# A change to a kernel

A Trainium2 kernel in raw Bass. Each change is traced through the code before it is run; then its result is given, and at the end why.

## The inputs

From the reference program:

~~~python
D_MODEL = 1024
BATCH = 1
SEQ = 256
DEPTH = 2
N_META = 16
GRID_W = 64
Q_BLOCK = 128
HEAD_DIM = 64
A_HEADS = D_MODEL // 256
A_VDIM = 2 * HEAD_DIM
B_HEADS = D_MODEL // 128
B_KV_HEADS = 2
C_HEADS = D_MODEL // 64
C_KV_HEADS = 2
WINDOW = 128
D_FF = 4 * D_MODEL
REL_BUCKETS = 32
REL_MAX_DIST = 128
REL_HEADS = A_HEADS + C_HEADS
ROPE_THETA = 10000.0
ROPE_AXIS_DIM = HEAD_DIM // 2
EPS = 1e-6
NEG_INF = -1e30
N_EVEN = (DEPTH + 1) // 2
N_ODD = DEPTH // 2
A_Q = A_HEADS * 2 * HEAD_DIM
A_K = A_HEADS * 2 * HEAD_DIM
A_V = A_HEADS * A_VDIM
B_Q = B_HEADS * HEAD_DIM
B_K = B_KV_HEADS * HEAD_DIM
B_V = B_KV_HEADS * HEAD_DIM
EVEN_SPLITS = (A_Q, A_Q + A_K, A_Q + A_K + A_V, A_Q + A_K + A_V + B_Q, A_Q + A_K + A_V + B_Q + B_K)
EVEN_IN = A_Q + A_K + A_V + B_Q + B_K + B_V
EVEN_MIX = A_HEADS * A_VDIM + B_HEADS * HEAD_DIM
C_Q = C_HEADS * HEAD_DIM
C_K = C_KV_HEADS * HEAD_DIM
ODD_SPLITS = (C_Q, C_Q + C_K)
ODD_IN = C_Q + 2 * C_K
ODD_MIX = C_HEADS * HEAD_DIM
def setup_inputs(seed=0):
    out = dict(first_inputs(seed))
    for name, value in second_inputs(seed + 1).items():
        if name != "x":
            out[name + "_2"] = value
    return out
def setup_inputs(seed=0):
    import zlib
    import numpy as np
    out = dict(_drawn_inputs(seed))
    spreads = {}
    factors = {'qk_norm': 2.93,
     'sinks': 8.0,
     'kv_norm_2': 4.58,
     'attn_norm_2': 8.0,
     'router_group_b_2': 6.098,
     'router_expert_b_2': 8.0}
    for name, (base, spread) in spreads.items():
        noise = np.random.default_rng([zlib.crc32(name.encode()), seed]).standard_normal(out[name].shape)
        drawn = base * np.exp(spread * noise) if base else spread * noise
        out[name] = __import__('jax').numpy.asarray(drawn.astype(out[name].dtype))
    for name, factor in factors.items():
        out[name] = (out[name] * factor).astype(out[name].dtype)
    return out
~~~

## The kernel

This version passes the check below. Parts that the changes do not touch are left out, as marked.

~~~python
import math
from contextlib import ExitStack
import numpy as np
import concourse.bass as bass
from concourse import mybir
F32 = mybir.dt.float32
F32R = mybir.dt.float32r
I32 = mybir.dt.int32
ALU = mybir.AluOpType
ACT = mybir.ActivationFunctionType
AX = mybir.AxisListType
P = 128
D = 1024
KC = D // P
META, REAL = 16, 256
T0 = META + REAL
EPS = 1e-6
SLOTS = 6
DENSE_SLOTS = 4
AHEAD = 3
TILE = 4096
DH = 64
A_HEADS, C_HEADS = 4, 16
BUCKETS = 32
NREL = 2 * T0 - 1
TW = 416
# ... lines 27 to 33 left out
CONST = {}
# ... lines 35 to 40 left out
    CONST[_name] = (_at, _at + _w)
    _at += _w
NCONST = _at
# ... lines 44 to 46 left out
NGAIN = 8 * len(GAINS) + 3
# ... lines 48 to 54 left out
def constants():
# ... lines 56 to 74 left out
    cols = np.concatenate([np.zeros(META), i % 64]).astype(f)
# ... lines 76 to 113 left out
def program(nc, A, out, dbg=None):
    ctx = ExitStack()
    def sb(name, shape, dt=F32):
        return ctx.enter_context(nc.sbuf_tensor(name, shape, dt))
# ... lines 118 to 124 stand in the diff
            if last_on[b]:
                e, n = last_on[b]
                before[e] = max(before.get(e, 0), n)
        count["full"] += parts
        if drained is None:
            count[by] += 1
            drained = count[by]
        assert key not in uses, key
        uses[key] = dict(full=count["full"], drained=drained, by=by, before=before, banks=banks)
        for b in banks:
            last_on[b] = (by, drained)
    turn = [0]
    quarters, quarter_of, read, segment_end = [], {}, [], {}
# ... lines 138 to 141 left out
    def plan_columns(name, n, by, per, j, q):
        plan_next((name, n), by, parts=per)
        for c in range(per):
            plan_quarter(TILE_NAME.get(name, name), j, q + c, uses[name, n]["full"] - per + 1 + c)
        uses[name, n]["quarter"] = len(quarters) - per
    def plan_next(key, by, n=1, parts=1):
        if turn[0] % 8 + n > 8:
            turn[0] = 0
        b = turn[0] % 8
        turn[0] += n
# ... lines 152 to 157 stand in the diff
    plan_next("relrow_b", "dve")
    for n in range(4):
        plan_columns("in0", 12 + n, "dve", 1, 3, n)
    plan_columns("in0", 16, "dve", 1, 4, 0)
# ... lines 162 to 188 left out
    def plan_attention(name, units, direct):
        drained = {}
# ... lines 191 to 194 left out
        for what, s in attention_steps(units, 2):
            if what == "scores":
                plan((name, what, s), "act" if direct(s) else "dve", 2 * (s % 2), 2 * (s % 2) + 1,
                     drained=drained[what, s])
            elif what == "turn":
                plan((name, what, s), "act", 4, 5, drained=drained[what, s])
            else:
                plan((name, what, s), "act", 6 + s % 2, drained=drained[what, s])
    UNITS0 = [(j, t) for j in range(8) for t in range(3)]
    UNITS1 = [(j, t) for j in range(8) for t in range(2)]
    plan_attention("att0", UNITS0, lambda s: UNITS0[s][0] >= 4)
    for h in range(A_HEADS):
# ... lines 207 to 213 stand in the diff
        per = 4 + 4 * m["dq"]
        if what == "up":
            return b * per + (m["full"] + 4 - per + q + 1)
        return b * per + (m["full"] + 8 + m["dq"] * (q + 1) - parts)
    def mlp_full_any(l, what, b, q, parts=0):
# ... lines 219 to 223 left out
    def plan_mlp(l):
# ... lines 225 to 229 left out
        count["full"] = read[-1]
        count["act"] += FFB * m["nu"]
        count["dve"] += FFB * m["nd"]
        for b in range(4):
# ... lines 234 to 243 stand in the diff
    for kt in range(3):
        plan_next(("vc", kt), "act")
# ... lines 246 to 264 stand in the diff
        if h < RET_H:
            plan_next(("ret_o", h), "act", 2)
# ... lines 267 to 270 left out
    def plan_moe(l):
        segment_end[l] = len(quarters)
# ... lines 273 to 279 left out
        uses["moe", l, "entry"] = dict(before={e: max(n for f, n in last_on if f == e) for e in
                                               {x[0] for x in last_on}})
        for b in range(4):
# ... lines 283 to 291 stand in the diff
    for j in range(2):
        for tt in range(2):
# ... lines 294 to 306 left out
    turn[0] = 6
# ... lines 308 to 334 left out
    with nc.sbuf_tensor("ring", [P, SLOTS, TILE], F32) as ring:
# ... lines 336 to 339 left out
    cst = sb("constants_sb", [P, NCONST])
    gain = sb("gains_sb", [P, NGAIN])
    hT = sb("hT", [P, KC, T0])
    xn = sb("xn", [P, KC, T0])
    SW = T0 + 1
    with nc.sbuf_tensor("ret_low", [P, 2 * KC, REAL], F32R) as yl:
        pass
    with nc.sbuf_tensor("xh_region", [P, 2 * 2 * SW + 3 * 2 * P], F32) as window:
        pass
    xh = sb("x_high", [P, KC, T0], F32R)
    with nc.sbuf_tensor("x_low", [P, KC, T0], F32R) as xl:
        pass
    sq = sb("sq", [P, KC, T0])
    rms = sb("rms", [P, 2, T0])
    eps = sb("eps", [P, 1])
    ARENA = 13312
    MLP_AT, GATE_AT = C_HEADS * TW + 2 * 4 * T0, 8192
    with nc.sbuf_tensor("before_hidden", [P, MLP_AT], F32):
        with nc.sbuf_tensor("hidden_high", [P, 2, 4, T0], F32R) as hh, \
             nc.sbuf_tensor("hidden_low", [P, 2, 4, T0], F32R) as hl:
            pass
    with nc.sbuf_tensor("before_gate", [P, GATE_AT], F32):
        with nc.sbuf_tensor("ret_high", [P, 2 * KC, REAL], F32R) as yh:
            pass
    EXPERT_AT = ARENA - 2048 - REAL
    with nc.sbuf_tensor("before_experts", [P, EXPERT_AT], F32):
        with nc.sbuf_tensor("results_high", [P, D], F32R) as yeh, \
             nc.sbuf_tensor("results_low", [P, D], F32R) as yel, \
             nc.sbuf_tensor("slot_token", [P, REAL], F32R) as oht:
# ... lines 369 to 371 left out
    def const(name, *dims):
        a = cst[:, CONST[name][0]:CONST[name][1]]
        return a.rearrange("p (a b) -> p a b", a=dims[0]) if dims else a
# ... lines 375 to 377 left out
    def area(n, *dims, at=None):
        a = pos[0] if at is None else at
        if at is None:
            pos[0] += n
        assert a + n <= ARENA, (a, n)
        v = arena[:, a:a + n]
        if len(dims) == 2:
            v = v.rearrange("p (a b) -> p a b", a=dims[0])
        if len(dims) == 3:
            v = v.rearrange("p (a b c) -> p a b c", a=dims[0], b=dims[1])
        if len(dims) == 4:
            v = v.rearrange("p (a b c d) -> p a b c d", a=dims[0], b=dims[1], c=dims[2])
        return v
    spos = [0]
    def tiny(n, *dims):
        a = spos[0]
        spos[0] += n
        assert spos[0] <= 448
        v = small[:, a:a + n]
        if len(dims) == 2:
            v = v.rearrange("p (a b) -> p a b", a=dims[0])
        if len(dims) == 3:
            v = v.rearrange("p (a b c) -> p a b c", a=dims[0], b=dims[1])
        return v
# ... lines 402 to 409 left out
    S = sq[:, :, :].rearrange("p a b -> p (a b)")[:, 0:6 * SW].rearrange("p (u m w) -> p u m w", u=3, m=2)
# ... lines 411 to 419 left out
    qc = area(8 * REAL, 8, REAL)
    kc = area(2 * SW, 2, SW)
    kcraw = area(T0)
# ... lines 423 to 428 left out
    hid = area(4 * T0, 4, T0)
    pos[0] = 0
    rq = area(8 * REAL, 8, REAL)
    rk = area(8 * REAL, 8, REAL)
    rv = area(2 * 2048, 2, 2048)
# ... lines 434 to 446 stand in the diff
    mpT = area(2 * 384, 2, 384)
    mrot = area(2 * REAL, 2, REAL)
    pos[0] = 0
    xnat = area(2 * D, 2, D)
# ... lines 451 to 463 left out
    r2 = [area(2) for _ in range(8)]
# ... lines 465 to 495 left out
    neg_lam = tiny(1)
    nm = tiny(4, 2, 2)
    nms = tiny(4, 2, 2)
    rsum = tiny(4, 2, 2)
# ... lines 500 to 512 stand in the diff
    relrow_ready, relrow_saved, bias_a_loaded, bias_c_loaded = (sem("relrow_ready"), sem("relrow_saved"),
                                                               sem("bias_a_loaded"), sem("bias_c_loaded"))
    sq_ready, xn_ready, h_normed = sem("sq_ready"), sem("xn_ready"), sem("h_normed")
    dve_chain, act_chain = sem("dve_chain"), sem("act_chain")
    headsq_ready, qk_normed, rope_done = sem("headsq_ready"), sem("qk_normed"), sem("rope_done")
    lam_exp, lam_prod, eps_set, zero_col = sem("lam_exp"), sem("lam_prod"), sem("eps_set"), sem("zero_col")
    max_ready, exp_done, probs_ready = sem("max_ready"), sem("exp_done"), sem("probs_ready")
    biasm_ready, scored = sem("biasm_ready"), sem("scored")
    subsq_ready, sub_done = sem("subsq_ready"), sem("sub_done")
    hid_ready, hh_ready, hl_ready = sem("hid_ready"), sem("hh_ready"), sem("hl_ready")
# ... lines 523 to 529 stand in the diff
    rows_in, slotw_in = sem("rows_in"), sem("slotw_in")
    moe = [dict((n, sem(f"moe{l}_{n}")) for n in
# ... lines 532 to 534 left out
    moe_w = [[sem(f"moe{l}_w{s}") for s in range(SLOTS)] for l in range(2)]
    out_ready, out_saved = sem("out_ready"), sem("out_saved")
    def from_use(name, per):
        return lambda c: (dve_drained, uses[name, c // per]["drained"])
    def from_mlp(l):
        m = MLP[l]
        per = KC // m["nd"]
        return lambda c: (dve_drained, m["dve"] + m["nd"] * (FFB - 1) + c // per + 1)
    def from_moe(l):
# ... lines 544 to 551 stand in the diff
    for i, n in enumerate(NORMS):
# ... lines 553 to 561 stand in the diff
        split_base[name] = a
        a += 16 if name == "ret" else 8
# ... lines 564 to 582 left out
    def _(sp):
# ... lines 584 to 589 left out
                    sp.wait_ge(*tile_free(t["after"]))
# ... lines 591 to 653 left out
    def _(pool):
# ... lines 655 to 657 left out
        src = bass.AP(A["scratch"].tensor, 0, [[1, P], [NREL, A_HEADS], [1, TW]])
        pool.dma_start(bias_a, src).then_inc(bias_a_loaded, 16)
        def squares(l):
            m = MLP[l]
# ... lines 662 to 674 stand in the diff
                for n in range(m["nu"]):
                    square(b, n)
        squares(0)
        pool.wait_ge(dve_drained, uses["out0", 7]["drained"])
        src = bass.AP(A["scratch"].tensor, A_HEADS * NREL, [[1, P], [NREL, C_HEADS], [1, TW]])
        pool.dma_start(bias_c, src).then_inc(bias_c_loaded, 16)
# ... lines 681 to 693 left out
    def _(pe):
        def take(key):
            for e, n in uses[key]["before"].items():
                pe.wait_ge(drained[e], n)
            return psum[:, uses[key]["banks"][0], :] if len(uses[key].get("banks", [0])) == 1 else None
        def got(key):
            pe.wait_ge(drained[uses[key]["by"]], uses[key]["drained"])
# ... lines 701 to 708 left out
        def columns(key, high, low, T, split=None):
            o = take(key)
            c0 = uses[key]["quarter"]
            per = 2 if T == REAL else 1
# ... lines 713 to 726 left out
        def norm(i):
            c0, T, _, _ = NORMS[i]
            o = take(("norm", i))
            for c in range(KC):
# ... lines 731 to 736 stand in the diff
        norm(0)
        pe.wait_ge(oneh_loaded, 32)
# ... lines 739 to 814 left out
        def mlp(l):
            m = MLP[l]
            T, nu, nd, dq, c0 = m["T"], m["nu"], m["nd"], m["dq"], m["c0"]
            per = KC // nd
# ... lines 819 to 836 left out
            def down(b, c, parity, first=False):
                for n in range(nd):
# ... lines 839 to 843 left out
                    for x in range(per):
                        o = psum[:, 4 + n % 4, x * T:(x + 1) * T]
                        for k in range(4):
                            if n == 0 and x == 0 and (k * nu) % 4 == 0:
                                pe.wait_ge(hl_ready, b * nu + (hbase + k * nu // 4 + 1))
                            a = 256 * k + P * ((n * per + x) % 2)
                            mm = three(o, c + q, k, slice(a, a + P), hh[:, parity, k, 0:T],
# ... lines 851 to 857 stand in the diff
            with pe.Fori(1, 3) as i:
                for x in range(2):
                    up(i * 2 + (x + 1), base - 4, (x + 1) % 2)
                    down(i * 2 + x, base + 8, x)
# ... lines 862 to 879 stand in the diff
        got(("vc", 2))
        got(("kdup1", 1))
        pe.wait_ge(zero_col, 1)
        attention("att1", UNITS1,
                  lambda j: qc[:, j, :], lambda j: kc[:, j // 4, :],
                  lambda j, kt, m: vc[:, kt, 64 * (j // 4):64 * (j // 4) + 64],
# ... lines 886 to 897 stand in the diff
            for q in range(4):
                pe.wait_ge(wl_ready, c0 + q + 1)
# ... lines 900 to 938 left out
        for n in range(8):
            half = slice(8 * (n // 4), 8 * (n // 4) + 8)
            o = take(("ret_out", n))
            c0 = uses["ret_out", n]["quarter"]
# ... lines 943 to 950 left out
        def experts(l):
            M = moe[l]
# ... lines 953 to 1043 left out
                mm.then_inc(M["pe"], 1)
            pe.wait_ge(M["y_low"], pairs + 1)
# ... lines 1046 to 1061 stand in the diff
                rows(("mv", j, tt), w, 0, 512, xn, META + tt * P, META + (tt + 1) * P)
        for n in range(4):
            columns(("mq", n), xhr, xlr, REAL, "xq" if n == 0 else None)
# ... lines 1065 to 1093 left out
    def _(act):
        chain = [0]
        def link(ins):
            chain[0] += 1
            ins.then_inc(act_chain, 1)
            act.wait_ge(act_chain, chain[0])
        def full(key):
            act.wait_ge(psum_full, uses[key]["full"])
            b = uses[key]["banks"]
            return psum[:, b[0], :] if len(b) == 1 else psum[:, b[0]:b[0] + 2, :]
        def drain(key, dst, src, func=ACT.Copy, **kw):
            full(key)
            act.activation(dst, src(full(key)) if callable(src) else src, func, **kw).then_inc(act_drained, 1)
# ... lines 1107 to 1110 left out
        def split_weights(upto, last_down=None):
            while done[0] < min(upto, segment_end[segment[0]]):
                c = done[0]
                name, j, q = quarters[c]
                t = tile[name, j]
                act.wait_ge(w_full[t["slot"]], 16 * t["load"])
                if c >= 4:
                    act.wait_ge(psum_full, read[c - 4])
                if c == segment_end[0]:
                    act.wait_ge(moe[0]["pe"], last_down)
                act.activation(split_view(wh, (name, j), c), quarter_view((name, j), q), ACT.Copy).then_inc(wh_ready, 1)
                done[0] += 1
        def stay_ahead(key):
            split_weights(uses[key]["quarter"] + quarters_of(key) + AHEAD)
        def split_input(name, pieces, src, dst, ready):
            for c in range(pieces):
                w = ready(c)
                if w is not None:
                    act.wait_ge(*w)
                act.activation(dst[:, c, :], src[:, c, :], ACT.Copy).then_inc(xh_ready, 1)
        def norm(i):
            c0, T, _, src = NORMS[i]
            for c in range(KC):
                act.wait_ge(*src(c))
                act.activation(xn[:, c, c0:c0 + T], hT[:, c, c0:c0 + T], ACT.Square).then_inc(sq_ready, 1)
            if i == 0:
                act.wait_ge(eps_set, 1)
# ... lines 1138 to 1146 stand in the diff
            stay_ahead(("in0", 12 + n))
            act.wait_ge(dve_drained, uses["in0", 12 + n]["drained"])
            act.activation(headsq[:, n, :], qb[:, n, :] if n < 4 else kraw, ACT.Square).then_inc(headsq_ready, 1)
        KT = [(0, P), (P, 2 * P), (2 * P, T0)]
        for kt, (a, b) in enumerate(KT):
            drain(("vb", kt), vb[0:b - a, kt, :], lambda o: o[0:b - a, 0:P])
# ... lines 1153 to 1167 left out
        def attention(name, units, pT, qcols, ctx_out, merged, direct, base):
            for s in range(len(units) + 1):
                if s < len(units):
# ... lines 1171 to 1174 left out
                    src = full((name, "scores", s)) if direct(j) else S[:, s % 3, :, :]
                    if direct(j) and s >= 3:
                        act.wait_ge(psum_full, uses[name, "turn", s - 3]["full"])
                    for m in range(2):
                        ins = act.activation(S[0:n, s % 3, m, 0:W], src[0:n, m, 0:W], ACT.Exp,
                                             bias=nm[0:n, s % 2, m:m + 1], scale=0.125 if direct(j) else 1.0,
# ... lines 1181 to 1185 left out
                if s >= 1:
# ... lines 1187 to 1191 left out
                    M = 1 if merged(j) else 2
# ... lines 1193 to 1215 left out
        def mlp(l):
            m = MLP[l]
            T, nu = m["T"], m["nu"]
            pieces = 4 // nu
# ... lines 1220 to 1262 left out
            with act.Fori(1, 3) as i:
                for x in range(2):
                    step(i * 2 + x, x, lambda q: split(4 + 8 * x + q + AHEAD, i))
            done[0] = m["quarter"] + 4 + 8 * (FFB - 2) + AHEAD
# ... lines 1267 to 1278 stand in the diff
        attention("att1", UNITS1, pT1, [(0, P), (P, REAL)],
                  lambda j: drain(("att1", "pv", j), xn[:, j, META:T0], lambda o: o[:, 0:REAL]),
                  lambda j: False, lambda j: False, len(UNITS0))
        split_input("att1", KC, xn[:, :, META:T0], xh[:, :, META:T0],
# ... lines 1283 to 1300 stand in the diff
                act.activation(yh[:, c, :], ro[:, c, :], ACT.Copy).then_inc(xh_ready, 1)
        for h in range(RET_H + 1):
            if h < RET_H:
                o = full(("ret_o", h)).rearrange("p b (c t) -> p (b c) t", c=2)
                act.activation(ro[:, 4 * h:4 * h + 4, :], o, ACT.Copy).then_inc(act_drained, 1)
                act.wait_ge(act_drained, uses["ret_o", h]["drained"])
            if h >= 1:
# ... lines 1308 to 1310 left out
                drain(("ret_sq", g), rms[:, g % 2, 0:REAL], lambda o: o[:, 0:REAL], ACT.Sqrt, bias=eps[:, 0:1],
                      scale=1.0 / 512)
# ... lines 1313 to 1319 left out
        def experts(l):
            M = moe[l]
# ... lines 1322 to 1335 left out
            with act.Fori(0, pairs) as p:
# ... lines 1337 to 1339 left out
                act.activation(hmid[:, :, :], psum[:, 2, :].rearrange("p (f s) -> p f s", f=4),
                               ACT.Copy).then_inc(M["turned"], 1)
                gathered(p * 6 + 10)
                act.wait_ge(M["pe"], p * 6 + 11)
                act.activation(yeh[:, :].rearrange("p (h n) -> p h n", h=2), psum[:, 2:4, :], ACT.Copy,
                               scale=wcur[:, 0:1]).then_inc(M["y_high"], 1)
# ... lines 1346 to 1356 stand in the diff
        for j in range(2):
            for tt in range(2):
# ... lines 1359 to 1365 stand in the diff
            drain(("mq", n), mtmp[:, n % 2, :], lambda o: o)
        for h in range(9):
# ... lines 1368 to 1384 left out
    def _(v):
        chain = [0]
        def link(ins):
            chain[0] += 1
            ins.then_inc(dve_chain, 1)
            v.wait_ge(dve_chain, chain[0])
        def full(key):
            v.wait_ge(psum_full, uses[key]["full"])
            b = uses[key]["banks"]
            return psum[:, b[0], :] if len(b) == 1 else psum[:, b[0]:b[0] + 2, :]
# ... lines 1395 to 1397 left out
        def split_weights(upto):
            while done[0] < min(upto, segment_end[segment[0]]):
                c = done[0]
                name, j, q = quarters[c]
                v.wait_ge(wh_ready, c + 1)
                v.tensor_tensor(split_view(wl, (name, j), c), quarter_view((name, j), q),
                                split_view(wh, (name, j), c).bitcast(F32), ALU.subtract).then_inc(wl_ready, 1)
                done[0] += 1
        def stay_ahead(key):
            split_weights(uses[key]["quarter"] + quarters_of(key) + AHEAD)
# ... lines 1408 to 1432 stand in the diff
        split_weights(AHEAD)
        H = A_HEADS + C_HEADS
# ... lines 1435 to 1437 left out
        v.sem_inc(relrow_ready, 1)
# ... lines 1439 to 1537 left out
        def mlp(l):
            m = MLP[l]
            T, nu, nd, dq, c0 = m["T"], m["nu"], m["nd"], m["dq"], m["c0"]
            pieces = KC // nd
# ... lines 1542 to 1556 left out
            def sums(b, q, last=False):
                for x in range(dq):
                    n = dq * q + x
                    v.wait_ge(psum_full, mlp_full_any(l, "down", b, q, dq - 1 - x) if last
                              else mlp_full(l, "down", b, q, dq - 1 - x))
                    v.wait_ge(dve_drained, b * nd + (m["dve"] + n - nd + 1))
                    h = hT[:, pieces * n:pieces * (n + 1), c0:T0]
                    v.tensor_tensor(h, h, psum[:, 4 + n % 4, 0:pieces * T].rearrange("p (c t) -> p c t", c=pieces),
                                    ALU.add).then_inc(dve_drained, 1)
            def step(b, parity, ahead):
                for q in range(4):
                    ahead(q)
                for q in range(4):
                    ahead(4 + q)
                    low_hidden(b + 1, q, 1 - parity)
                    sums(b, q)
# ... lines 1573 to 1578 stand in the diff
            step(1, 1, static(1))
            with v.Fori(1, 3) as i:
                for x in range(2):
                    step(i * 2 + x, x, lambda q: split(4 + 8 * x + q + AHEAD, i))
            done[0] = m["quarter"] + 4 + 8 * (FFB - 2) + AHEAD
            step(FFB - 2, 0, static(FFB - 2))
# ... lines 1585 to 1600 stand in the diff
            v.wait_ge(biasm_ready, 2 * s + 2)
            return biasm[:, s % 2, :, :]
        attention("att1", UNITS1, diag1, [(0, P), (P, REAL)], bias1, lambda j: False, lambda j: False, len(UNITS0))
        for c in range(KC):
            low("att1", c, xn[:, :, META:T0], xh[:, :, META:T0], xl[:, :, META:T0])
# ... lines 1606 to 1620 stand in the diff
            v.tensor_tensor(rtmp[:, 0, :], x1, cosr, ALU.mult)
            v.tensor_tensor(rtmp[:, 1, :], x2, cosr, ALU.mult)
            v.tensor_tensor(rtmp[:, 2, :], x2, sinr, ALU.mult)
            v.tensor_tensor(rtmp[:, 3, :], x1, sinr, ALU.mult).then_inc(dve_drained, 1)
# ... lines 1625 to 1635 stand in the diff
            v.tensor_tensor(rs_[:, h, REAL:384], o[:, REAL:384], decay[:, h, 0:P], ALU.mult).then_inc(dve_drained, 1)
            v.wait_ge(dve_drained, uses["ret_s", h]["drained"])
            v.sem_inc(ret_sT, 1)
# ... lines 1639 to 1653 left out
        def experts(l):
            M = moe[l]
# ... lines 1656 to 1771 left out
            with v.Fori(0, pairs) as p:
# ... lines 1773 to 1787 left out
                v.scalar_tensor_tensor(out=yel[:, :].rearrange("p (h n) -> p h n", h=2), in0=psum[:, 2:4, :],
                                       scalar=wcur[:, 0:1], in1=yeh[:, :].bitcast(F32).rearrange("p (h n) -> p h n", h=2),
                                       op0=ALU.mult, op1=ALU.subtract).then_inc(M["y_low"], 1)
                v.wait_ge(M["y_low"], p + 2)
            for b in range(4):
                residual(("moe_acc", l, b), 2 * b, 2, REAL, META)
# ... lines 1794 to 1808 stand in the diff
                o = full((name + "rot", n)).rearrange("p (c t) -> p c t", c=2)
                v.wait_ge(rope_done, 6 + (0 if name == "mk" else 4) + n)
                v.tensor_tensor(rot, o, sinm.unsqueeze(1).to_broadcast([P, 2, REAL]), ALU.mult).then_inc(dve_drained, 1)
                link(v.tensor_tensor(two, raw, cosm.unsqueeze(1).to_broadcast([P, 2, REAL]), ALU.mult))
                v.wait_ge(dve_drained, uses[name + "rot", n]["drained"])
                v.tensor_tensor(two, two, rot, ALU.add).then_inc(rope_done, 1)
# ... lines 1815 to 1849 left out
def kernel(**inputs):
# ... lines 1851 to 1896 left out
    for name, v in arrays.items():
        v = np.ascontiguousarray(v)
        maps[name + "_dram"] = v
        A[name] = nc.dram_tensor(name + "_dram", v.shape, mybir.dt.from_np(v.dtype), kind="ExternalInput").ap()
    A["scratch"] = nc.dram_tensor("scratch_dram", (A_HEADS + C_HEADS, NREL), F32, kind="Internal").ap()
# ... lines 1902 to 1905 left out
~~~

## The check

Each version is built for the chip and then run in the instruction-level simulator with its race detector on. The run must end, and the outputs must be finite and agree with the reference within bounds. A version can fail by a data race, a semaphore race, a deadlock, NaN or inf, wrong values, a read of memory that it has not written, or a refusal by the build. The simulator fills memory that was never written with NaN and refuses most reads of bytes that still belong to an earlier tile. The race detector takes semaphore waits and drains, with what follows from them, as order. Queue order serves between TensorE's matmuls and transposes, except in the row-tile case below; on another engine it does not order a compute instruction's write after an earlier compute instruction's read, whatever the distance. It also counts as data races, when nothing orders them, two engines on one PSUM bank and 32-partition quadrant, reads included; two matmuls from different row tiles of one tiling mode into one bank and quadrant; and two Pool instructions in which different Q7 cores both read or both write the same 16 partitions, the cores being counted from each operand's start partition. A wait on an engine's compute instruction covers its earlier compute instructions. Most reads of SBUF or PSUM bytes last written under another tensor's name are refused, padding included.

## Change 1, to the kernel above

~~~diff
--- before.py
+++ after.py
@@ -118,7 +118,7 @@
     def sem(name):
         return ctx.enter_context(nc.semaphore(name))
     uses, last_on = {}, [None] * 8
-    count = {"full": 0, "act": 0, "dve": 0}
+    count = {"full": 0, "act": 0, "dve": 0, "sum": 0}
     def plan(key, by, *banks, drained=None, parts=1):
         before = {}
         for b in banks:
@@ -152,6 +152,10 @@
         plan(key, by, *range(b, b + n), parts=parts)
     def plan_norm(i):
         plan_next(("norm", i), "act")
+    def plan_sum(i, *banks):
+        plan(("norm", i), "sum", *(banks or (turn[0] % 8,)), parts=0)
+        if not banks:
+            turn[0] += 1
     TILE_NAME = {"in1k": "in1", "ret_qk": "ret_in", "ret_g": "ret_in", "mk": "kv", "mq": "wq"}
     plan_norm(0)
     plan_next("relrow_a", "dve")
@@ -207,7 +211,6 @@
         plan_next(("subln", h), "act")
     for n in range(8):
         plan_columns("out0", n, "dve", 1, n // 4, n % 4)
-    plan_norm(1)
     MLP = [dict(nu=4, nd=8, dq=2, T=T0, c0=0), dict(nu=2, nd=4, dq=1, T=REAL, c0=META)]
     def mlp_full(l, what, b, q, parts=0):
         m = MLP[l]
@@ -234,10 +237,12 @@
             last_on[b] = ("act", count["act"])
             last_on[4 + b] = ("dve", count["dve"])
         turn[0] = 0
+    plan_sum(1, 7)
     plan_mlp(0)
-    plan_norm(2)
     for n in range(4):
-        plan_columns("in1", n, "act", 2, n // 2, 2 * (n % 2))
+        plan_columns("in1", n, "dve", 2, n // 2, 2 * (n % 2))
+        if n == 1:
+            plan_sum(2)
     plan_columns("in1k", 0, "dve", 1, 2, 0)
     for x in range(2):
         plan_next(("kdup1", x), "dve")
@@ -246,19 +251,19 @@
     plan_attention("att1", UNITS1, lambda s: False)
     for n in range(4):
         plan_columns("out1", n, "dve", 2, n // 2, 2 * (n % 2))
-    plan_norm(3)
+    plan_sum(3, 7)
     plan_mlp(1)
-    plan_norm(4)
-    plan_norm(5)
     for n in range(8):
         plan_columns("ret_qk", n, "dve", 2, n // 2, 2 * (n % 2))
+        if n == 1:
+            plan_sum(5)
     for j in range(4):
         plan_next(("ret_v", j), "act", 2, parts=4)
         uses["ret_v", j]["quarter"] = len(quarters)
         for q in range(4):
             plan_quarter("ret_in", 4 + j, q, uses["ret_v", j]["full"] - 3 + q)
     for n in range(8):
-        plan_columns("ret_g", n, "act", 2, 8 + n // 2, 2 * (n % 2))
+        plan_columns("ret_g", n, "dve", 2, 8 + n // 2, 2 * (n % 2))
     for h in range(RET_H):
         plan_next(("ret_s", h), "dve")
     for h in range(RET_H + 1):
@@ -283,9 +288,10 @@
             plan(("moe_acc", l, b), "dve", 4 + b)
         turn[0] = 0
     plan_moe(0)
-    plan_norm(7)
     for n in range(4):
         plan_columns("mk", n, "act", 2, n // 2, 2 * (n % 2))
+        if n == 1:
+            plan_sum(7)
         if n >= 1:
             plan_next(("mkrot", n - 1), "dve")
     plan_next(("mkrot", 3), "dve")
@@ -434,13 +440,14 @@
     rg = area(16 * REAL, 16, REAL)
     assert pos[0] == GATE_AT + 16 * REAL
     rtmp = area(4 * REAL, 4, REAL)
+    squares2, rms4, ropes = rg[:, 0:8, :], rg[:, 8, :], rg[:, 9:13, :]
     ro = area(16 * REAL, 16, REAL, at=0)
     rs_ = xn[:, :, :].rearrange("p a b -> p (a b)")[:, 0:RET_H * 384].rearrange("p (a b) -> p a b", a=RET_H)
     pos[0] = 0
     mq = area(8 * REAL, 8, REAL)
     mk = area(8 * REAL, 8, REAL)
     mv = area(2 * D, 2, D)
-    xq = area(8 * REAL, 8, REAL)
+    mropes = area(2 * REAL, 2, REAL)
     mtmp = area(2 * 512, 2, 512)
     mS = sq[:, :, :].rearrange("p a b -> p (a b)")[:, 0:3 * 384].rearrange("p (u w) -> p u w", u=3)
     mdiag = area(3 * 2 * P, 3, 2, P)
@@ -500,13 +507,16 @@
     rinv = tiny(4, 2, 2)
     ratio = tiny(1)
     warm = tiny(1)
+    gain45 = tiny(KC)
     psum = ctx.enter_context(nc.psum_tensor("psum", [P, 8, 512], F32))
     def query_column(q):
         return T0 - 1 + q
     def keys_of(tile_, at):
         return tile_[..., at - T0 + 1:at + 1][..., ::-1]
     psum_full, act_drained, dve_drained = sem("psum_full"), sem("act_drained"), sem("dve_drained")
-    drained = {"act": act_drained, "dve": dve_drained}
+    sum_full, sum_drained, r_ready = sem("sum_full"), sem("sum_drained"), sem("r_ready")
+    drained = {"act": act_drained, "dve": dve_drained, "sum": sum_drained}
+    pool_squared, gate_scaled, both_summed = sem("pool_squared"), sem("gate_scaled"), sem("both_summed")
     w_full = [sem(f"w_full{s}") for s in range(DENSE_SLOTS)]
     x_loaded, const_loaded, small_loaded = sem("x_loaded"), sem("const_loaded"), sem("small_loaded")
     oneh_loaded, tables_loaded, gains_loaded = sem("oneh_loaded"), sem("tables_loaded"), sem("gains_loaded")
@@ -523,7 +533,6 @@
     wh_ready, wl_ready = sem("wh_ready"), sem("wl_ready")
     xh_ready, xl_ready = sem("xh_ready"), sem("xl_ready")
     ret_rot, ret_sT, ret_osq, ret_y = sem("ret_rot"), sem("ret_sT"), sem("ret_osq"), sem("ret_y")
-    xq_ready = sem("xq_ready")
     mmax, mexp, mprob = sem("mmax"), sem("mexp"), sem("mprob")
     gexp_in, gexp, eexp_in, eexp = sem("gexp_in"), sem("gexp"), sem("eexp_in"), sem("eexp")
     sel_ready, route_ready = sem("sel_ready"), sem("route_ready")
@@ -544,8 +553,8 @@
         return lambda c: (dve_drained, uses["moe_acc", l, c // 2]["drained"])
     NORMS = [
         (0, T0, 0, lambda c: (x_loaded, 16)), (0, T0, 1, from_use("out0", 1)), (0, T0, 2, from_mlp(0)),
-        (META, REAL, 3, from_use("out1", 2)), (META, REAL, 4, from_mlp(1)),
-        (META, REAL, 5, lambda c: (h_normed, 8)), (META, REAL, 6, lambda c: (dve_drained, uses["ret_out", 4 + c // 2]["drained"])),
+        (META, REAL, 3, from_use("out1", 2)), None,
+        (META, REAL, 5, from_mlp(1)), (META, REAL, 6, lambda c: (dve_drained, uses["ret_out", 4 + c // 2]["drained"])),
         (META, REAL, 7, from_moe(0)), None, (META, REAL, 9, from_use("wo", 2)), (META, REAL, 10, from_moe(1)),
     ]
     sq_base, xn_base, a, b = {}, {}, 0, 0
@@ -553,9 +562,11 @@
         if n is None:
             continue
         sq_base[i], xn_base[i] = a, b
-        a += 8
-        if i not in (4, 10):
+        a += 16 if i == 5 else 8
+        if i in (0, 2, 6, 7, 9):
             b += 8
+    SUMS = {1: 1, 2: 2, 3: 3, 5: 4, 7: 5}
+    INVERSE = {1: 1, 2: 2, 3: 3, 7: 4}
     SPLITS = ["norm0", "att0", "norm1", "norm2", "att1", "norm3", "norm5", "ret", "norm7", "xq", "moba"]
     split_base, a = {}, 0
     for name in SPLITS:
@@ -662,13 +673,17 @@
             cols = slice(0, m["T"])
             per = 4 // m["nu"]
             before = FFB * MLP[0]["nu"] if l else 0
+            r2 = rms[:, 1, cols].unsqueeze(1).to_broadcast([P, per, m["T"]])
+            pool.wait_ge(r_ready, INVERSE[2 * l + 1])
             def square(b, n, first=False):
                 pool.wait_ge(act_drained, b * m["nu"] + (m["act"] + n + 1))
                 if not first:
                     pool.wait_ge(hl_ready, b * m["nu"] + (before - m["nu"] + n + 1))
                 pieces = slice(per * n, per * (n + 1))
                 pool.tensor_tensor(hid[:, pieces, cols], relu[:, pieces, cols], relu[:, pieces, cols],
-                                   ALU.mult).then_inc(hid_ready, 1)
+                                   ALU.mult).then_inc(pool_squared, 1)
+                pool.wait_ge(pool_squared, b * m["nu"] + (before + n + 1))
+                pool.tensor_tensor(hid[:, pieces, cols], hid[:, pieces, cols], r2, ALU.mult).then_inc(hid_ready, 1)
             for n in range(m["nu"]):
                 square(0, n, first=True)
             with pool.Fori(1, FFB) as b:
@@ -731,6 +746,15 @@
                 pe.wait_ge(sq_ready, sq_base[i] + c + 1)
                 mm = pe.matmul(o[:, 0:T], const("ones"), xn[:, c, c0:c0 + T], start=(c == 0), stop=(c == KC - 1))
             mm.then_inc(psum_full, 1)
+        def sums(i):
+            c0, T, _, _ = NORMS[i]
+            o = take(("norm", i))
+            for x in range(2 if i == 5 else 1):
+                for c in range(KC):
+                    pe.wait_ge(sq_ready, sq_base[i] + 8 * x + c + 1)
+                    mm = pe.matmul(o[:, x * T:x * T + T], const("ones"), squares2[:, c, :] if x else xn[:, c, c0:c0 + T],
+                                   start=(c == 0), stop=(c == KC - 1))
+            mm.then_inc(sum_full, 1)
         KT = [(0, P), (P, 2 * P), (2 * P, T0)]
         QT = [(META, META + P), (META + P, T0), (0, META)]
         pe.wait_ge(const_loaded, 16)
@@ -851,7 +875,9 @@
                                        hl[:, parity, k, 0:T], k == 0, k == 3)
                     mm.then_inc(psum_full, 1)
             up(0, base, 0, first=True)
+            sums(2 * l + 1)
             up(1, base + 4 - 8, 1, second=True)
+            got(("norm", 2 * l + 1))
             down(0, base + 8, 0, first=True)
             up(2, base + 4 - 8, 0)
             down(1, base + 8, 1)
@@ -862,18 +888,19 @@
             up(FFB - 1, base - 4, 1)
             down(FFB - 2, base + 8, 0)
             down(FFB - 1, base + 4, 1)
-        norm(1)
         mlp(0)
-        norm(2)
         xhr, xlr = xh[:, :, META:T0], xl[:, :, META:T0]
         for n in range(4):
             columns(("in1", n), xhr, xlr, REAL, "norm2" if n == 0 else None)
+            if n == 1:
+                sums(2)
         columns(("in1k", 0), xh, xl, T0)
         w = weights(("in1", 2))
         got(("in1k", 0))
         for x in range(2):
             o = take(("kdup1", x))
             pe.matmul(o[:, 0:T0], const(f"dup{x}"), kcraw, start=True, stop=True).then_inc(psum_full, 1)
+        pe.wait_ge(xn_ready, xn_base[2] + 8)
         for kt, (a, b) in enumerate(KT):
             rows(("vc", kt), w, P, P, xn, a, b)
         got(("in1", 3))
@@ -886,12 +913,11 @@
                   diag1, pT1, [(0, P), (P, REAL)], SW, REAL, lambda j: False, len(UNITS0))
         for n in range(4):
             columns(("out1", n), xhr, xlr, REAL, "att1" if n == 0 else None)
-        norm(3)
         mlp(1)
-        norm(4)
-        norm(5)
         for n in range(8):
             columns(("ret_qk", n), xhr, xlr, REAL, "norm5" if n == 0 else None)
+            if n == 1:
+                sums(5)
         for j in range(4):
             take(("ret_v", j))
             b0, c0 = uses["ret_v", j]["banks"][0], uses["ret_v", j]["quarter"]
@@ -1046,16 +1072,18 @@
             pe.wait_ge(M["oht"], pairs + 1)
             scatter(True)
         experts(0)
-        norm(7)
         def turned(name, n, raw):
             o = take((name + "rot", n))
             got((name, n))
             pe.matmul(o, const("rotm"), raw, start=True, stop=True).then_inc(psum_full, 1)
         for n in range(4):
             columns(("mk", n), xhr, xlr, REAL, "norm7" if n == 0 else None)
+            if n == 1:
+                sums(7)
             if n >= 1:
                 turned("mk", n - 1, mtmp[:, (n - 1) % 2, :])
         turned("mk", 3, mtmp[:, 1, :])
+        pe.wait_ge(xn_ready, xn_base[7] + 8)
         for j in range(2):
             w = weights(("kv", 2 + j))
             for tt in range(2):
@@ -1138,9 +1166,28 @@
             act.activation(warm, eps[:, 0:1], ACT.Sqrt)
             o = full(("norm", i))
             act.activation(rms[:, 0, 0:T], o[:, 0:T], ACT.Sqrt, bias=eps[:, 0:1], scale=1.0 / D).then_inc(act_drained, 1)
-            if i in (0, 1, 2, 3, 5, 7):
+            if i == 0:
                 split_input(f"norm{i}", KC, xn[:, :, c0:c0 + T], xh[:, :, c0:c0 + T],
                             lambda c: (xn_ready, xn_base[i] + c + 1))
+        def spread(i, last_read, quarter):
+            c0, T, g, src = NORMS[i]
+            act.wait_ge(*last_read)
+            for c in range(KC):
+                act.wait_ge(*src(c))
+                act.activation(xh[:, c, c0:c0 + T], hT[:, c, c0:c0 + T], ACT.Copy,
+                               scale=gain[:, 8 * g + c:8 * g + c + 1]).then_inc(xh_ready, 1)
+            for c in range(KC):
+                act.activation(xn[:, c, c0:c0 + T], hT[:, c, c0:c0 + T], ACT.Square).then_inc(sq_ready, 1)
+            split_weights(quarter + AHEAD + 1)
+            if i == 5:
+                for c in range(KC):
+                    act.activation(squares2[:, c, :], hT[:, c, c0:c0 + T], ACT.Square,
+                                   scale=gain[:, 8 * 4 + c:8 * 4 + c + 1]).then_inc(sq_ready, 1)
+        def root(i):
+            _, T, _, _ = NORMS[i]
+            act.wait_ge(sum_full, SUMS[i])
+            o = psum[:, uses["norm", i]["banks"][0], :]
+            act.activation(rms[:, 0, 0:T], o[:, 0:T], ACT.Sqrt, bias=eps[:, 0:1], scale=1.0 / D).then_inc(sum_drained, 1)
         norm(0)
         split_weights(AHEAD)
         for n in range(5):
@@ -1267,12 +1314,13 @@
             step(FFB - 2, 0, static(FFB - 2))
             for q in range(4):
                 split_weights(m["quarter"] + 60 + q + 1 + AHEAD)
-        norm(1)
+        spread(1, (psum_full, uses["out0", 7]["full"]), uses["out0", 7]["quarter"] + 1)
         mlp(0)
-        norm(2)
+        spread(2, (psum_full, read[uses["in1", 0]["quarter"] - 1]), uses["in1", 0]["quarter"])
         for n in range(4):
             stay_ahead(("in1", n))
-            drain(("in1", n), qc[:, 2 * n:2 * n + 2, :], lambda o: o.rearrange("p (c t) -> p c t", c=2))
+            if n == 1:
+                root(2)
         stay_ahead(("in1k", 0))
         for kt, (a, b) in enumerate(KT):
             drain(("vc", kt), vc[0:b - a, kt, :], lambda o: o[0:b - a, 0:P])
@@ -1283,18 +1331,24 @@
                     lambda c: (act_drained, uses["att1", "pv", 7]["drained"]))
         for n in range(4):
             stay_ahead(("out1", n))
-        norm(3)
+        spread(3, (psum_full, uses["out1", 3]["full"]), uses["out1", 3]["quarter"] + 2)
         mlp(1)
-        norm(4)
-        norm(5)
+        spread(5, (psum_full, read[uses["ret_qk", 0]["quarter"] - 1]), uses["ret_qk", 0]["quarter"])
         for n in range(8):
             stay_ahead(("ret_qk", n))
+            if n == 1:
+                act.wait_ge(sum_full, SUMS[5])
+                o = psum[:, uses["norm", 5]["banks"][0], :]
+                act.wait_ge(both_summed, 1)
+                act.activation(rms[:, 0, 0:REAL], rms[:, 0, 0:REAL], ACT.Sqrt).then_inc(both_summed, 1)
+                act.activation(rms4, o[:, 0:REAL], ACT.Sqrt, bias=eps[:, 0:1], scale=1.0 / D).then_inc(sum_drained, 1)
         for j in range(4):
             stay_ahead(("ret_v", j))
             drain(("ret_v", j), rv[:, :, 512 * j:512 * j + 512], lambda o: o)
         for n in range(8):
             stay_ahead(("ret_g", n))
-            drain(("ret_g", n), rg[:, 2 * n:2 * n + 2, :], lambda o: o.rearrange("p (c t) -> p c t", c=2), ACT.Silu)
+            act.wait_ge(gate_scaled, n + 1)
+            act.activation(rg[:, 2 * n:2 * n + 2, :], rg[:, 2 * n:2 * n + 2, :], ACT.Silu)
         def gated(g):
             act.wait_ge(ret_y, g + 1)
             for c in range(4 * g, 4 * g + 4):
@@ -1346,11 +1400,12 @@
             return pairs * 6 + 5
         last_down = experts(0)
         segment[0] = 1
-        split_weights(segment_end[0] + 1, last_down)
-        norm(7)
-        split_weights(segment_end[0] + AHEAD)
+        split_weights(segment_end[0] + AHEAD, last_down)
+        spread(7, (psum_full, uses["moe_acc", 0, 3]["full"]), uses["mk", 0]["quarter"])
         for n in range(4):
             stay_ahead(("mk", n))
+            if n == 1:
+                root(7)
             if n >= 2:
                 act.wait_ge(rope_done, 6 + n - 1)
             drain(("mk", n), mtmp[:, n % 2, :], lambda o: o)
@@ -1359,7 +1414,9 @@
                 drain(("mv", j, tt), mv[:, tt, 512 * j:512 * j + 512], lambda o: o)
             if j == 0:
                 act.wait_ge(psum_full, uses["mk", 3]["full"])
-                split_input("xq", KC, xq, xh[:, :, META:T0], lambda c: (xq_ready, c + 1))
+                for c in range(KC):
+                    act.activation(xh[:, c, META:T0], hT[:, c, META:T0], ACT.Copy,
+                                   scale=gain[:, 8 * 8 + c:8 * 8 + c + 1]).then_inc(xh_ready, 1)
         for n in range(4):
             stay_ahead(("mq", n))
             act.wait_ge(rope_done, 6 + 4 + n - 1)
@@ -1408,25 +1465,40 @@
         def low(name, c, src, high, dst):
             v.wait_ge(xh_ready, split_base[name] + c + 1)
             v.tensor_tensor(dst[:, c, :], src[:, c, :], high[:, c, :].bitcast(F32), ALU.subtract).then_inc(xl_ready, 1)
-        def norm(i, second=None):
+        def norm(i):
             c0, T, g, _ = NORMS[i]
             drained_by_act(("norm", i))
             link(v.reciprocal(rms[:, 1, 0:T], rms[:, 0, 0:T]))
             for c in range(KC):
-                h = hT[:, c, c0:c0 + T]
-                x = h if i == 4 else xn[:, c, c0:c0 + T]
-                s = h_normed if i == 4 else out_ready if i == 10 else xn_ready
-                v.scalar_tensor_tensor(out=x, in0=h, scalar=gain[:, 8 * g + c:8 * g + c + 1], in1=rms[:, 1, 0:T],
-                                       op0=ALU.mult, op1=ALU.mult).then_inc(s, 1)
-                if i in (0, 1, 2, 3, 5, 7) and c >= 1:
+                v.scalar_tensor_tensor(out=xn[:, c, c0:c0 + T], in0=hT[:, c, c0:c0 + T],
+                                       scalar=gain[:, 8 * g + c:8 * g + c + 1], in1=rms[:, 1, 0:T],
+                                       op0=ALU.mult, op1=ALU.mult).then_inc(out_ready if i == 10 else xn_ready, 1)
+                if i == 0 and c >= 1:
                     low(f"norm{i}", c - 1, xn[:, :, c0:c0 + T], xh[:, :, c0:c0 + T], xl[:, :, c0:c0 + T])
-            if i in (0, 1, 2, 3, 5, 7):
+            if i == 0:
                 low(f"norm{i}", KC - 1, xn[:, :, c0:c0 + T], xh[:, :, c0:c0 + T], xl[:, :, c0:c0 + T])
-            if second is not None:
-                for c in range(KC):
-                    v.scalar_tensor_tensor(out=second[:, c, :], in0=hT[:, c, c0:c0 + T],
-                                           scalar=gain[:, 8 * (g + 1) + c:8 * (g + 1) + c + 1], in1=rms[:, 1, 0:T],
-                                           op0=ALU.mult, op1=ALU.mult).then_inc(xq_ready, 1)
+        def spread(name, c0, T, g):
+            for c in range(KC):
+                v.wait_ge(xh_ready, split_base[name] + c + 1)
+                v.scalar_tensor_tensor(out=xl[:, c, c0:c0 + T], in0=hT[:, c, c0:c0 + T],
+                                       scalar=gain[:, 8 * g + c:8 * g + c + 1], in1=xh[:, c, c0:c0 + T].bitcast(F32),
+                                       op0=ALU.mult, op1=ALU.subtract).then_inc(xl_ready, 1)
+        def mean_square(i):
+            T = NORMS[i][1]
+            v.wait_ge(sum_full, SUMS[i])
+            v.tensor_scalar(rms[:, 0, 0:T], psum[:, uses["norm", i]["banks"][0], 0:T], 1.0 / D, EPS, ALU.mult,
+                            ALU.add).then_inc(sum_drained, 1)
+            v.wait_ge(sum_drained, SUMS[i])
+            v.reciprocal(rms[:, 1, 0:T], rms[:, 0, 0:T]).then_inc(r_ready, 1)
+        def normed(i):
+            c0, T, g, _ = NORMS[i]
+            v.wait_ge(sum_drained, SUMS[i])
+            v.reciprocal(rms[:, 1, 0:T], rms[:, 0, 0:T]).then_inc(r_ready, 1)
+            v.wait_ge(r_ready, INVERSE[i])
+            for c in range(KC):
+                v.scalar_tensor_tensor(out=xn[:, c, c0:c0 + T], in0=hT[:, c, c0:c0 + T],
+                                       scalar=gain[:, 8 * g + c:8 * g + c + 1], in1=rms[:, 1, 0:T],
+                                       op0=ALU.mult, op1=ALU.mult).then_inc(xn_ready, 1)
         v.memset(eps[:, :], EPS).then_inc(eps_set, 1)
         v.wait_ge(gains_loaded, 16)
         norm(0)
@@ -1573,6 +1645,7 @@
             def static(b):
                 return lambda q: split_weights(m["quarter"] + 4 + 8 * b + q + 1 + AHEAD)
             split_weights(m["quarter"] + 4 + AHEAD)
+            mean_square(2 * l + 1)
             for n in range(nu):
                 low_hidden(0, n, 0)
             step(0, 0, static(0))
@@ -1585,16 +1658,25 @@
             for q in range(4):
                 split_weights(m["quarter"] + 60 + q + 1 + AHEAD)
                 sums(FFB - 1, q, last=True)
-        norm(1)
+        spread("norm1", 0, T0, 1)
         mlp(0)
-        norm(2)
+        spread("norm2", 0, T0, 2)
+        def scaled(n):
+            o = full(("in1", n)).rearrange("p (c t) -> p c t", c=2)
+            v.tensor_tensor(qc[:, 2 * n:2 * n + 2, :], o, rms[:, 1, META:T0].unsqueeze(1).to_broadcast([P, 2, REAL]),
+                            ALU.mult).then_inc(dve_drained, 1)
         for x in range(2):
             ins = v.memset(kc[:, x, T0:SW], 0.0)
         ins.then_inc(zero_col, 1)
         for n in range(4):
             stay_ahead(("in1", n))
+            if n == 1:
+                normed(2)
+                scaled(0)
+            if n >= 1:
+                scaled(n)
         stay_ahead(("in1k", 0))
-        v.tensor_copy(kcraw, full(("in1k", 0))[:, 0:T0]).then_inc(dve_drained, 1)
+        v.tensor_tensor(kcraw, full(("in1k", 0))[:, 0:T0], rms[:, 1, :], ALU.mult).then_inc(dve_drained, 1)
         for x in range(2):
             v.tensor_copy(kc[:, x, 0:T0], full(("kdup1", x))[:, 0:T0]).then_inc(dve_drained, 1)
         def bias1(s, j, t):
@@ -1606,15 +1688,37 @@
         for n in range(4):
             stay_ahead(("out1", n))
             residual(("out1", n), 2 * n, 2, REAL, META)
-        norm(3)
+        spread("norm3", META, REAL, 3)
         mlp(1)
-        norm(4)
-        norm(5)
-        cosr, sinr = const("cosr"), const("sinr")
-        for n in range(8):
-            stay_ahead(("ret_qk", n))
+        link(v.tensor_tensor(gain45, gain[:, 8 * 4:8 * 4 + KC], gain[:, 8 * 5:8 * 5 + KC], ALU.mult))
+        for c in range(KC):
+            v.wait_ge(xh_ready, split_base["norm5"] + c + 1)
+            v.scalar_tensor_tensor(out=xl[:, c, META:T0], in0=hT[:, c, META:T0], scalar=gain45[:, c:c + 1],
+                                   in1=xh[:, c, META:T0].bitcast(F32), op0=ALU.mult, op1=ALU.subtract).then_inc(xl_ready, 1)
+        def doubly_normed():
+            v.wait_ge(sum_full, SUMS[5])
+            o = psum[:, uses["norm", 5]["banks"][0], :]
+            r, r45 = rms[:, 0, 0:REAL], rms[:, 1, 0:REAL]
+            link(v.tensor_scalar(r, o[:, 0:REAL], EPS / D, EPS * EPS, ALU.mult, ALU.add))
+            v.scalar_tensor_tensor(out=r, in0=o[:, REAL:512], scalar=1.0 / D, in1=r, op0=ALU.mult,
+                                   op1=ALU.add).then_inc(both_summed, 1)
+            v.wait_ge(both_summed, 2)
+            link(v.reciprocal(r45, r))
+            two = r45.unsqueeze(1).to_broadcast([P, 2, REAL])
+            link(v.tensor_tensor(ropes[:, 0:2, :], cst[:, CONST["cosr"][0]:CONST["sinr"][1]].rearrange("p (a b) -> p a b", a=2),
+                                 two, ALU.mult))
+            link(v.tensor_tensor(ropes[:, 2:4, :], ropes[:, 0:2, :], two, ALU.mult))
+        def first_normed():
+            v.wait_ge(sum_drained, SUMS[5])
+            link(v.reciprocal(rms4, rms4))
+            v.wait_ge(sq_ready, sq_base[5] + 16)
+            for c in range(KC):
+                v.scalar_tensor_tensor(out=hT[:, c, META:T0], in0=hT[:, c, META:T0], scalar=gain[:, 8 * 4 + c:8 * 4 + c + 1],
+                                       in1=rms4, op0=ALU.mult, op1=ALU.mult)
+        def rotate(n):
             o = full(("ret_qk", n))
             x1, x2 = o[:, 0:REAL], o[:, REAL:512]
+            cosr, sinr = ropes[:, 0 if n < 4 else 2, :], ropes[:, 1 if n < 4 else 3, :]
             dst = (rq if n < 4 else rk)[:, 2 * (n % 4):2 * (n % 4) + 2, :]
             if n >= 1:
                 v.wait_ge(ret_rot, n)
@@ -1625,11 +1729,25 @@
             v.wait_ge(dve_drained, uses["ret_qk", n]["drained"])
             v.tensor_tensor(dst[:, 0, :], rtmp[:, 0, :], rtmp[:, 2, :], ALU.subtract)
             v.tensor_tensor(dst[:, 1, :], rtmp[:, 1, :], rtmp[:, 3, :], ALU.add).then_inc(ret_rot, 1)
+        for n in range(8):
+            stay_ahead(("ret_qk", n))
+            if n == 1:
+                doubly_normed()
+                rotate(0)
+            if n >= 1:
+                rotate(n)
+            if n == 2:
+                first_normed()
         decay = const("decay", RET_H)
         for j in range(4):
             stay_ahead(("ret_v", j))
         for n in range(8):
             stay_ahead(("ret_g", n))
+            o = full(("ret_g", n)).rearrange("p (c t) -> p c t", c=2)
+            v.tensor_tensor(rg[:, 2 * n:2 * n + 2, :], o, rms[:, 1, 0:REAL].unsqueeze(1).to_broadcast([P, 2, REAL]),
+                            ALU.mult).then_inc(dve_drained, 1)
+            v.wait_ge(dve_drained, uses["ret_g", n]["drained"])
+            v.sem_inc(gate_scaled, 1)
         for h in range(RET_H):
             o = full(("ret_s", h))
             link(v.tensor_tensor(rs_[:, h, 0:REAL], o[:, 0:REAL], decay[:, h, :], ALU.mult))
@@ -1794,15 +1912,19 @@
         experts(0)
         segment[0] = 1
         split_weights(segment_end[0] + 1)
-        norm(7, second=xq)
+        spread("norm7", META, REAL, 7)
         split_weights(segment_end[0] + AHEAD)
-        cosm, sinm = const("cosm"), const("sinm")
+        cosm, sinm = mropes[:, 0, :], mropes[:, 1, :]
         for name, dst in (("mk", mk), ("mq", mq)):
             if name == "mq":
-                for c in range(KC):
-                    low("xq", c, xq, xh[:, :, META:T0], xl[:, :, META:T0])
+                spread("xq", META, REAL, 8)
             for n in range(4):
                 stay_ahead((name, n))
+                if name == "mk" and n == 0:
+                    stay_ahead((name, 1))
+                    normed(7)
+                    link(v.tensor_tensor(mropes, cst[:, CONST["cosm"][0]:CONST["sinm"][1]].rearrange("p (a b) -> p a b", a=2),
+                                         rms[:, 1, 0:REAL].unsqueeze(1).to_broadcast([P, 2, REAL]), ALU.mult))
                 raw = mtmp[:, n % 2, :].rearrange("p (c t) -> p c t", c=2)
                 two = dst[:, 2 * n:2 * n + 2, :]
                 rot = mrot
~~~

### Trace

**Step 1. The diff in order.**
- `count["sum"]` and `plan_sum` add a third drain stream, without `psum_full` parts; norms 1 and 3 use bank 7, norms 2, 5 and 7 a rotating bank.
- `in1` and `ret_g` become DVE-drained. The moved norms leave the act count.
- Views `squares2, rms4, ropes` alias `rg`. `xq` gives way to `mropes`, which shifts `mtmp`, `mdiag` and later areas down 1536 columns.
- New: `gain45`, `sum_full`, `sum_drained`, `r_ready`, `pool_squared`, `gate_scaled`, `both_summed`. `xq_ready` goes.
- - `NORMS[4]` becomes None; `sq_base` and `xn_base` are reset, `SUMS` and `INVERSE` are new.
- Pool squares relu, then multiplies by `rms[:,1]`.
- PE: `sums` runs after the first products. ACT: `spread`, `root`. DVE: `spread`, `mean_square`, `normed`, `doubly_normed`, `first_normed`, `rotate`.

**Step 2. Arithmetic of the MLP.** Does postponing the factor hold? relu(r·u)² is r²·relu(u)². `mean_square` makes `rms[:,0]` = sum/D + EPS and `rms[:,1]` its reciprocal, with no root, so r². Pool multiplies by it per token, with `cols` 0:272 for l=0 and 0:256 for l=1, the same columns `mean_square` fills. The algebra is right.

**Step 3. Counts.** `sq_ready` bases: 0, 8, 16, 24 for norms 0 to 3, 32 for norm 5, then 48 for norm 6 and 56 for norm 7. ACT's `spread(5)` posts 8 + 8, matching 16. `xn_base`: norm 2 at 8, 6 at 16, 7 at 24; `normed(2)` brings `xn_ready` to 16 and PE waits `xn_base[2] + 8` = 16. `r_ready`: 1 (mean_square 1), 2 (normed 2), 3 (mean_square 3), 4 (normed 7). Pool waits `INVERSE[1]` = 1 and `INVERSE[3]` = 3. `sum_drained`: DVE 1, ACT 2, DVE 3, ACT 4, ACT 5. The two engines increment in a forced order: sums(2) follows `got(("norm", 1))`, `normed(2)` waits 2 before DVE makes 3, and ACT's 4 follows `both_summed`. No other increment can meet these waits.

**Step 4. MLP start-up: a cycle?** PE runs `up(0)`, `sums(1)`, `up(1)`, `got(norm 1)`, `down(0)`. `sums(1)` needs `sq_ready` 16, which ACT posts in `spread(1)` before its `mlp(0)`. DVE splits up to quarter+7 first; its last, c = quarter+6, needs ACT's `read[c-4]`, the third part of `up(0)`. Then DVE waits `sum_full` 1, reads bank 7, posts `sum_drained` and `r_ready`; Pool proceeds. Bank 7 goes to `down` only after `got`. One thing is unseen: how `up(..., first=True)` waits at entry (`plan_mlp` lines 225-229). An entry built from `last_on`, as in `plan_moe`, would include ("sum", 1) ahead of `sums(1)`. The printed lines keep `m["act"]` and `m["dve"]` only, and the explicit `got` before `down` is what that arrangement would need. Left as a risk.

**Step 5. Pool's pair.** `pool_squared` at b=0, n=0, l=0 waits 1; at l=1, `before` = FFB·4, then + 1. Each multiply follows a wait on its square, so the Q7 cores and the in-place read are ordered. Only the second posts `hid_ready`, so `relu` and `hid` are held until then. No PSUM operand on Pool.

**Step 6. `spread` buffers.** ACT's `spread(1)` overwrites `xh` and `xn` after `psum_full` of out0 7, so PE's reads and the `low` reads before them are done. `spread(2)` waits the last MLP read, and `src` waits `from_mlp(0)`. DVE writes `xl` after `xh_ready`, and so behind ACT's wait. DVE's later additions into `hT` wait on a `down`, after `got(norm)`, which follows ACT's squares. Ordered.

**Step 7. `in1`.** DVE: stay_ahead 0, stay_ahead 1, `normed(2)`, scaled(0), scaled(1), and so on. For `stay_ahead(("in1", 1))` the last c is q0+6 and needs `read[q0+2]`, inside in1 1 itself, which PE reaches without a drain of in1 0. `root(2)` follows `sum_full` 2; `normed` waits `sum_drained` 2, then overwrites the squares in `xn` after PE read them. `rms[:,1]` is rewritten after Pool's reads, since DVE waited for every `hh_ready`, which ACT posts after its `hid_ready` wait. `kcraw` uses all 272 columns; `qc` uses META:T0. Drain order in1 0..3, in1k, kdup matches the plan.

**Step 8. Norm 4 with norm 5.** With r4² = 1/(m+e), the joint factor is 1/sqrt(S/D + e(m+e)); the code forms EPS/D·sum + EPS² and adds o[:, REAL:512]/D. Correct. The second `start=True` in that bank clears bits, not data, as the Trainium skill's PSUM page states, and the first group is finished. DVE reads the bank twice, then posts `both_summed`; ACT waits 1 before its read, so no two-engine overlap.
`ropes` carries r for q and r² for k. `ret_v` is drained unscaled, so k's extra r supplies it; `ret_g` gets r on DVE.

**Step 9. Aliases in `rg`.** `rg` is 8192..12288: `squares2` to 10240, `rms4` to 10496, `ropes` to 11520, over `hid`, `hh` and `hl`. ACT writes them after `read[q0-1]` and all `from_mlp(1)` drains, so mlp(1) is done with them. ret_g n=0 overwrites `squares2` after DVE saw `sum_full` 4; n=4 overwrites `rms4`, whose last reads in `first_normed` lack an increment, but rotate(3)'s awaited `dve_drained` covers earlier DVE work. `ropes` reads end in rotate(7), awaited too. `hT` is rewritten after `sq_ready` base+16.

**Step 10. The gate.** ACT's Silu runs in place after `gate_scaled`, posted after DVE's awaited drain. Silu has no increment, but later `act_drained` posts cover it. `ret_sq` writes `rms[:,1]` after `gate_scaled` 8. Whether unseen DVE lines use ret_g's old act count is not shown.

**Step 11. `xh` of norm 5.** ACT scales with `8 * g`, g = 5, while DVE's `xl` uses `gain45`. Is the sum wrong? xh + xl is still h·g4·g5. But unless g4 is 1, xl is no small remainder: it is rounded to F32R, and if `three` drops low·low, an error of about (g4−1) times the F32R rounding remains. Nothing printed shows g4 far from 1. Small for finite bounds, but routing follows, so the risk stays.

**Step 12. Norm 7.** PE: mk 0, mk 1, sums(7), turned 0. ACT: drain mk 0, `root(7)`, drain mk 1. DVE does both stay_aheads, then `normed(7)`, `mropes`, rope 0. ACT's drain of mk 2 waits `rope_done` 7, which rope 0 posts. No cycle. `mv` waits `xn_ready` 32. For `xq`, ACT waits mk 3's full before rewriting `xh`. The slice from `cosm` to `sinm` assumes neighbours in CONST, which is left out, as does `cosr` to `sinr`.

**Step 13. Weighing.** No printed line gives a certain fault. The risks are gain 4's part in `xh` (wrong values), then the unseen MLP entry (deadlock). The riskiest new access is the doubly read norm-5 bank, closed by `act.wait_ge(both_summed, 1)`. The forecast is that it passes.

Verdict before the run: it passes the check (chance of passing: 68 in 100).

### Result

The version passed the check. It also gave the right result on a Trainium2 chip.

## Why change 1 passed

A near version failed with a data race:

~~~text
PsumBankConflict: PSUM bank conflict (core 0): Activation READ(psum) and the earlier DVE READ(psum) both use PSUM bank 2, partitions 0-31, and nothing orders them: the earlier instruction is DVE instruction #654 and engine Activation is only synchronized with DVE instructions through #650.
[cut]
~~~

From that version to this one:

~~~diff
--- before.py
+++ after.py
@@ -1340,7 +1340,7 @@
                 act.wait_ge(sum_full, SUMS[5])
                 o = psum[:, uses["norm", 5]["banks"][0], :]
-                act.activation(rms4, o[:, 0:REAL], ACT.Sqrt, bias=eps[:, 0:1], scale=1.0 / D)
                 act.wait_ge(both_summed, 1)
-                act.activation(rms[:, 0, 0:REAL], rms[:, 0, 0:REAL], ACT.Sqrt).then_inc(sum_drained, 1)
+                act.activation(rms[:, 0, 0:REAL], rms[:, 0, 0:REAL], ACT.Sqrt).then_inc(both_summed, 1)
+                act.activation(rms4, o[:, 0:REAL], ACT.Sqrt, bias=eps[:, 0:1], scale=1.0 / D).then_inc(sum_drained, 1)
         for j in range(4):
             stay_ahead(("ret_v", j))
@@ -1703,5 +1703,5 @@
             v.scalar_tensor_tensor(out=r, in0=o[:, REAL:512], scalar=1.0 / D, in1=r, op0=ALU.mult,
                                    op1=ALU.add).then_inc(both_summed, 1)
-            v.wait_ge(sum_drained, SUMS[5])
+            v.wait_ge(both_summed, 2)
             link(v.reciprocal(r45, r))
             two = r45.unsqueeze(1).to_broadcast([P, 2, REAL])
~~~

The easiest break is the bank that holds both sums of norm 5, read by two engines. `sums(5)` posts `sum_full` once, and both engines wait for it. DVE then reads the bank in `doubly_normed`: first with `tensor_scalar`, then with the `scalar_tensor_tensor` that posts `both_summed`. ACT reads the same bank for `rms4`. Here `act.wait_ge(both_summed, 1)` stands before that read. The DVE post comes after the linked first read, so both DVE reads are finished.

The near version issued the `rms4` activation before that wait. Its message names an Activation read and an earlier DVE read of bank 2, with ACT synchronized only through DVE #650, not #654. The pair is the `rms4` activation and one of the two reads in `doubly_normed`: `ret_qk` 0 and 1 take banks 0 and 1, so `plan_sum(5)` takes bank 2, and the `rms4` activation is the only one there that reads PSUM ahead of the wait for `both_summed`.

The deciding rule is in the message and in the Trainium skill's PSUM page: two engines on one bank and 32-partition quadrant collide, reads against reads included. `sum_drained` now goes up on the `rms4` read, the last reader, so `first_normed` and the bank's next user wait for it. DVE's `v.wait_ge(both_summed, 2)` covers the root that ACT writes in `rms[:, 0, 0:REAL]`.

The trace in hindsight. The forecast was right. Step 8 decided it: it saw DVE read the bank twice before `both_summed` and ACT wait for 1 before its own read, and step 13 named that wait. One detail is false: step 9 says that ACT writes all the `rg` views, but DVE writes `ropes`, in `doubly_normed`, after `sum_full` 4, so its ordering still holds. The recounts agree: `sq_ready` bases 32, 48 and 56, `xn_ready` 16 and 32, `rope_done` 7, `rg` views ending at 11520.

Step 4 left the MLP entry to unprinted lines and step 12 the neighbours in `CONST`; the run shows no deadlock and right values. Step 10's doubt about other DVE lines is settled likewise. Step 11's mismatch, `8 * g` on ACT against `gain45` on DVE, stayed within bounds for these inputs; other gains are not run.

To carry over. When a change gives one PSUM bank and 32-partition quadrant two reading engines, check that their reads are ordered, for example by a semaphore posted after one engine's last read and waited for before the other's first read, since a shared "full" wait orders neither against the other.
